# A change to a kernel

A Trainium2 kernel in raw Bass. Each change is traced through the code before it is run; then its result is given, and at the end why.

## The inputs

From the reference program:

~~~python
D_MODEL = 1024
BATCH = 1
SEQ = 512
DEPTH = 2
N_A = DEPTH // 2
N_B = DEPTH - N_A
POOL_WINDOWS = (2, 4, 8, 16)
N_POOL_GROUPS = len(POOL_WINDOWS)
GROUP_CH = D_MODEL // N_POOL_GROUPS
HEAD_DIM = 64
N_Q_HEADS = D_MODEL // HEAD_DIM
N_KV_HEADS = 4
Q_PER_KV = N_Q_HEADS // N_KV_HEADS
WINDOW = 128
BLOCK = 128
ROPE_THETA = 10000.0
ATTN_SCALE = 1.0 / math.sqrt(HEAD_DIM)
NEG_INF = -1e30
D_FF = 2816
CONV_WIDTH = 3
RMS_EPS = 1e-6
N_MIXERS = 2
N_A_LAYERS = (DEPTH + 1) // 2
N_B_LAYERS = DEPTH // 2
NORM_EPS = 1e-5
D_FF_2 = 4 * D_MODEL
N_MOD = 6
S5_WIDTH = D_MODEL
S5_GROUP = 16
S5_GROUPS = S5_WIDTH // S5_GROUP
S5_STATE = 64
S5_CHUNK = 128
S5_DT_MIN = 0.001
S5_DT_MAX = 0.1
M2_D_INNER = 2 * D_MODEL
M2_HEADDIM = 64
M2_HEADS = M2_D_INNER // M2_HEADDIM
M2_GROUPS = 4
M2_HPG = M2_HEADS // M2_GROUPS
M2_STATE = 128
M2_CONV = 4
M2_CHUNK = 128
M2_CONV_DIM = M2_D_INNER + 2 * M2_GROUPS * M2_STATE
M2_IN_DIM = M2_D_INNER + M2_CONV_DIM + M2_HEADS
M2_DT_MIN = 0.001
def setup_inputs(seed=0):
    out = dict(first_inputs(seed))
    for name, value in second_inputs(seed + 1).items():
        if name != "x":
            out[name + "_2"] = value
    return out
def setup_inputs(seed=0):
    import zlib
    import numpy as np
    out = dict(_drawn_inputs(seed))
    spreads = {}
    factors = {'ffn_conv_b': 3.481,
     'norm_mix_g_2': 5.718,
     'norm_mlp_g_2': 3.869,
     's5_lambda_re_2': 64.0,
     's5_lambda_im_2': 64.0,
     's5_log_dt_2': 64.0,
     's5_b_re_2': 64.0,
     's5_b_im_2': 64.0,
     's5_c_re_2': 64.0,
     's5_c_im_2': 64.0,
     's5_b_glu_2': 8.0,
     'm2_conv_b_2': 43.194,
     'm2_d_2': 52.16,
     'm2_norm_g_2': 25.917}
    for name, (base, spread) in spreads.items():
        noise = np.random.default_rng([zlib.crc32(name.encode()), seed]).standard_normal(out[name].shape)
        drawn = base * np.exp(spread * noise) if base else spread * noise
        out[name] = jnp.asarray(drawn.astype(out[name].dtype))
    for name, factor in factors.items():
        out[name] = (out[name] * factor).astype(out[name].dtype)
    return out
~~~

## The kernel

This version passes the check below. Parts that the changes do not touch are left out, as marked.

~~~python
from contextlib import ExitStack, contextmanager
import numpy as np
import concourse.bass as bass
from concourse import mybir
P = 128
T = 512
D = 1024
DC = D // P
FF = 2816
FC = FF // P
FH = FC // 2
MC = 4 * D // P
MH = MC // 2
DI = 2 * D
ZC = DI // P
XC = (DI + 2 * 4 * P) // P
NH2 = DI // 64
NB = T // P
# ... lines 19 to 21 left out
NEG = -1e30
# ... lines 23 to 49 left out
for _name, _cols in [
# ... lines 51 to 54 left out
    ("m2_conv_b", XC), ("m2_d", ZC), ("m2_norm", ZC), ("dt_bias", 1), ("a_log", 1), ("sinks", 16),
# ... lines 56 to 62 left out
TWO_PI_C = 2 * np.pi - TWO_PI_A - TWO_PI_B
MAGIC = 1.5 * 2 ** 23
UPPER = 2 * P + 64 + 4 * P
# ... lines 66 to 69 left out
    def after(self, k=1):
# ... lines 71 to 84 left out
def build(nc, weights, ada, vecs, consts, x_in, pos_in, s5_b, s5_c, out, stop=None):
    f32, f32r, i32 = mybir.dt.float32, mybir.dt.float32r, mybir.dt.int32
    ALU, ACT, AX = mybir.AluOpType, mybir.ActivationFunctionType, mybir.AxisListType
    ADD, SUB, MUL, MAX = ALU.add, ALU.subtract, ALU.mult, ALU.max
    at = [16512]
    def place(name, cols, dt=f32, offset=None):
        if offset is None:
            offset, at[0] = at[0], at[0] + (cols * 4 + 31) // 32 * 32
        return nc.alloc_sbuf_tensor_at(name, [P, cols], dt, offset=offset)
    KB = 1024
# ... lines 95 to 104 left out
    tg, tv, gl = place("tg", 2 * T), place("tv", 2 * T), place("gl", 2 * T)
    sq, sqsum, rstd = place("sq", 2 * T), place("sqsum", T), place("rstd", T)
# ... lines 107 to 109 left out
    ident, perm, ones = place("ident", P), place("perm", P), place("ones", P)
    at[0] = (at[0] + 31) // 32 * 32
    W0 = at[0]
    assert W0 + 5 * KB + 512 <= 229344, W0
    ada_w, ada_acc = place("ada_w", TILE, offset=A0 + 56 * KB), place("ada_acc", 2 * P, offset=W0 + 2 * KB)
    PW = 16 + T
    hp = place("pool_h", DC * PW, offset=A0)
    win = [place("pool_s0", 2 * PW, offset=H0), place("pool_s1", 2 * PW, offset=H0 + 5 * KB)]
    edge = place("pool_edge", 4 * 16, offset=H0 + 12 * KB)
    dd_hi, dd_lo = place("pool_d_hi", DC * T, f32r, offset=A0 + 20 * KB), place("pool_d_lo", DC * T, f32r, offset=A0 + 40 * KB)
    cosT, sinT = place("cos", T, offset=A0 + 16 * KB), place("sin", T, offset=A0 + 18 * KB)
    kdup = place("kdup", 4 * (P + T), offset=A0 + 20 * KB)
    posi = place("posi", T, i32, offset=W0 + 3 * KB)
    v_tok = place("v_tok", (NB + 1) * 256, offset=A0 + 48 * KB)
    s_sb = place("s_sb", 2 * 1024, offset=A0)
    p_t = place("p_t", 2 * 1024, offset=A0 + 8 * KB)
    masks = place("masks", 4 * P, offset=W0)
    mx = place("mx", 6 * 8, offset=W0 + 5 * KB)
    q = f
    cos5, sin5, turn5 = (place(n, 32 * P, offset=A0 + 16 * KB * k) for k, n in enumerate(("cos5", "sin5", "turn5")))
    b_raw, b_bar = place("b_raw", 2048, offset=A0 + 48 * KB), place("b_bar", 2048, offset=A0 + 56 * KB)
    b_tmp = turn5[:, 0:1024]
    b_t = b_raw
    c_mat = place("c_mat", 3072, offset=S0)
    small = place("small", 32 * 32, offset=W0)
    w5 = [[place(f"s5_w{u}{k}", T, offset=H0 + (4 * u + k) * 2 * KB) for k in range(4)] for u in range(2)]
    p5 = [[place(f"s5_p{u}{k}", T, offset=(H0 + (8 + 4 * u + k) * 2 * KB)) for k in range(4)] for u in range(2)]
    ub = sq
    bu5 = [place(f"s5_bu{u}", 2 * T, offset=A0 + (36 + 4 * u) * KB) for u in range(2)]
    g5 = [[place(f"s5_g{u}{k}", T, offset=A0 + (32 + 12 * u + 2 * k) * KB) for k in range(2)] for u in range(2)]
    zt, xbc = place("zt", ZC * T, offset=A0), place("xbc", XC * T, offset=A0 + 32 * KB)
    xdt, xdtd = place("xdt", NB * T, offset=H0), place("xdtd", NB * T, offset=H0 + 8 * KB)
    prev = place("prev", 3 * T, offset=H0 + 16 * KB)
# ... lines 143 to 150 stand in the diff
    acs_t, dt_t, decay, diag = (sq[:, k * P:(k + 1) * P] for k in range(4))
    ps = nc.psum_tensor("ps", [P, 8 * T], f32).__enter__()
    def bank(b, cols=T, p0=0, p1=P, off=0):
        return ps[p0:p1, b * T + off:b * T + off + cols]
    NORM, MOD = 4, 5
    def v(name, col=0, p=P):
        a, n = VECS[name]
        if isinstance(col, int):
            assert col < n
            return vec[0:p, a + col:a + col + 1]
        return vec[0:p, bass.ds(col + a, 1)]
# ... lines 162 to 164 left out
    def chunk(t, c, n=1):
        return t[:, c * T:(c + n) * T] if isinstance(c, int) else t[:, bass.ds(c * T, n * T)]
    def as3(ap, a):
        return ap.rearrange("p (a b) -> p a b", a=a)
    sems = {}
    def sem(name):
        if name not in sems:
            sems[name] = nc.semaphore(name).__enter__()
        return sems[name]
# ... lines 174 to 201 left out
    def _(sp):
# ... lines 203 to 205 left out
        sp.dma_start(edge[:, :], consts[:, 2 * P:2 * P + 64]).then_inc(sem("edge_landed"), 16)
# ... lines 207 to 212 left out
        for name, tiles, width, _ in phases:
# ... lines 214 to 223 left out
            if name == "pool":
                sp.dma_start(ident[:, :], consts[:, 0:P]).then_inc(sem("ident_landed"), 16)
                sp.dma_start(perm[:, :], consts[:, P:2 * P]).then_inc(sem("perm_landed"), 16)
                sp.dma_start(masks[:, :], consts[:, 2 * P + 64:UPPER]).then_inc(sem("masks_landed"), 16)
# ... lines 228 to 237 left out
    def _(pe):
# ... lines 239 to 288 left out
        def norm_sum_matmul():
# ... lines 290 to 293 left out
            nc.tensor.matmul(bank(NORM), ones[:, :], sqsum[:, :], start=True, stop=True).then_inc(norm_sum, 1)
# ... lines 295 to 305 left out
        def rope_pair():
            for s in range(2):
                pe.wait_ge(sem("qraw"), C["qraw"].after())
                nc.tensor.matmul(bank(6 + s), perm[:, :], chunk(tg, s), start=True, stop=True).then_inc(sem("rot"), 1)
# ... lines 310 to 312 left out
        for grp in range(4):
# ... lines 314 to 332 left out
        for k_ in ("act", "dve"):
            pe.wait_ge(acc_free[k_], freed[k_]["kproj"])
# ... lines 335 to 338 left out
        for n in range(NB):
# ... lines 340 to 348 left out
        pe.wait_ge(sem("ident_landed"), 16)
        pe.wait_ge(sem("rope_done"), 10)
        pe.wait_ge(sem("k_copied"), 2)
        UNITS = 4 * NB
        def scores(i):
# ... lines 354 to 356 left out
            for hh in range(4):
                h = 4 * gkv + hh
                p0, c0, k0 = 64 * (h % 2), (h // 2) * T + n * P, gkv * (P + T) + n * P
                last = nc.tensor.matmul(bank(hh % 2, 256, off=256 * (hh // 2)), q[p0:p0 + 64, c0:c0 + P],
                                        kdup[p0:p0 + 64, k0:k0 + 256], start=True, stop=True)
# ... lines 362 to 364 left out
        for i in range(UNITS):
# ... lines 366 to 370 left out
            for kb_ in range(2):
                for hh in range(4):
                    o = (i % 2) * 1024 + hh * 256 + kb_ * P
                    last = nc.tensor.transpose(bank(2 + kb_, P, off=hh * P), s_sb[:, o:o + P], ident[:, :])
# ... lines 375 to 381 left out
            for par in range(2):
                for kb_ in range(2):
                    o, v0 = (i % 2) * 1024 + kb_ * 512 + par * 256, (n + kb_) * 256 + gkv * 64
                    last = nc.tensor.matmul(as3(bank(6, 256, 64 * par, 64 * par + 64), 2), v_tok[:, v0:v0 + 64],
                                            as3(p_t[:, o:o + 256], 2), start=(kb_ == 0), stop=(kb_ == 1))
# ... lines 387 to 397 left out
        for half in range(2):
            pe.wait_ge(sem("b_bar_done"), half + 1)
            for j in range(DC):
                last = nc.tensor.transpose(bank(6 + j // 4, P, off=(j % 4) * P),
                                           b_bar[:, half * 1024 + j * P:half * 1024 + (j + 1) * P], ident[:, :])
            last.then_inc(sem("b_t_psum"), 1)
            pe.wait_ge(sem("b_t_done"), half + 1)
        for k_ in ("act", "dve"):
            pe.wait_ge(acc_free[k_], freed[k_]["s5_glu"])
        pe.wait_ge(sem("c_ready"), 1)
        S = {"bu": Count(1), "ub": Count(), "h": Count(), "y": Count(2)}
        def inputs5(j):
# ... lines 410 to 412 left out
            for i in range(4):
                rhs = ub[32 * i:32 * i + 32, j * P:(j + 1) * P]
                for half in range(2):
                    last = nc.tensor.matmul(bank(i, P, off=half * P),
# ... lines 417 to 437 left out
        with rounds(pe, NB - 1, *[(c, DC) for c in S.values()]):
# ... lines 439 to 455 left out
        for k_ in ("act", "dve"):
            pe.wait_ge(acc_free[k_], freed[k_]["m2_dt"])
        linear_tile("m2_dt", DC, 1, h_hi, h_lo, h_ready, 56)
        pe.wait_ge(sem("dt_copied"), 1)
        phase("m2_z", DC, 2, h_hi, h_lo, h_ready, 56)
        pe.wait_ge(sem("acs_done"), 1)
        for k_, row in enumerate((acs_row, dt_row)):
            for c in range(NB):
                last = nc.tensor.transpose(bank(6, 32, off=k_ * P + c * 32), row[0:32, c * P:(c + 1) * P], ident[0:32, 0:32])
# ... lines 465 to 470 stand in the diff
        pe.wait_ge(sem("cdec_done"), 1)
        for grp in range(4):
            Bf, Cf = 16 + grp, 20 + grp
            blk = lambda ch, c: xbc[:, ch * T + c * P:ch * T + (c + 1) * P]
            for c in range(NB):
                for q_ in range(4):
                    last = nc.tensor.transpose(bank(c, P, off=q_ * P), blk(4 * grp + q_, c), ident[:, :])
# ... lines 478 to 480 left out
            for c in range(NB - 1):
                last = nc.tensor.transpose(bank(4, P, off=c * P), blk(Bf, c), ident[:, :])
            last.then_inc(sem("bt_done"), 1)
            for c in range(NB):
                last = nc.tensor.matmul(bank(5, P, off=c * P), blk(Bf, c), blk(Cf, c), start=True, stop=True)
            last.then_inc(sem("cb_done"), 1)
            pe.wait_ge(sem("bt_copied"), grp + 1)
            for c in range(NB - 1):
                pe.wait_ge(sem("xdtd_done"), 3 * grp + c + 1)
                nc.tensor.matmul(bank((6, 7, 4)[c]), b_tok[:, c * P:(c + 1) * P], xdtd[:, c * T:(c + 1) * T],
# ... lines 491 to 507 stand in the diff
                        pe.wait_ge(sem("y_summed"), pair - 1)
                    for c in range(1, NB):
# ... lines 510 to 525 stand in the diff
                pe.wait_ge(sem("gsq_done"), 4 * grp + q_ + 1)
                last = nc.tensor.matmul(bank(4), ones[:, :], chunk(ea, q_ % 2), start=(q_ == 0), stop=(q_ == 3))
                last.then_inc(sem("gsum_done"), 1)
        phase("m2_out", ZC, 1, a_hi, a_lo, sem("y_split"), 0)
        norm_sum_matmul()
        if stop == "x7":
            return
        mlp(1)
    @block.scalar
    def _(act):
# ... lines 536 to 538 left out
        def split_hi():
# ... lines 540 to 545 left out
            nc.scalar.activation(w_hi[:, u * TILE:(u + 1) * TILE], raw[:, u * TILE:(u + 1) * TILE],
                                 ACT.Copy).then_inc(w_hi_done, 1)
# ... lines 548 to 577 left out
        def split_norm(dst, shift=None):
            for c in range(DC):
                act.wait_ge(hf_done, C["hf"].after())
                b = 0.0 if shift is None else shift(c)
                nc.scalar.activation(chunk(dst, c), chunk(tg, c % 2), ACT.Identity, bias=b).then_inc(h_hi_done, 1)
# ... lines 583 to 591 left out
        for c in range(DC):
            act.wait_ge(sem("pool_df"), c + 1)
            nc.scalar.activation(chunk(dd_hi, c), chunk(f, c), ACT.Copy).then_inc(sem("pool_dhi"), 1)
        norm_start()
        for grp in range(4):
# ... lines 597 to 599 left out
            for m in range(2):
                ins = nc.scalar.activation(chunk(f, 2 * grp + m), bank(2 * (grp % 2) + m), ACT.Identity,
                                           scale=v("pool_scale", 2 * grp + m))
            ins.then_inc(pool_out, 1)
# ... lines 604 to 611 left out
        def ffn(layer):
            wcol, bcol = 3 * 2 * FC * layer, 2 * FC * layer
            hidden = Count()
            def conv_glu(u):
                j = hidden.now()
                for m, t in ((0, tg), (1, tv)):
# ... lines 618 to 622 left out
                nc.scalar.activation(chunk(gl, u), chunk(tg, u), ACT.Gelu_apprx_tanh).then_inc(gelu_done, 1)
                act.wait_ge(prod_done, C["prod"].after())
                nc.scalar.activation(chunk(a_hi, slot.now()), chunk(gl, u), ACT.Copy).then_inc(a_hi_done, 1)
# ... lines 626 to 628 left out
            def copy_out(u):
                nc.scalar.activation(chunk(f, out_chunk.now()), bank(2 * u), ACT.Copy).then_inc(acc_free["act"], 1)
# ... lines 631 to 658 left out
        def copy_raw(u):
            for m in range(2):
                act.wait_ge(rope_done, C["qraw"].now())
                nc.scalar.activation(chunk(tg, m), bank(2 * u + m), ACT.Copy).then_inc(qraw, 1)
# ... lines 663 to 666 left out
        for m in range(2):
            nc.scalar.activation(chunk(tg, m), bank(2 * (g.n % 2) + m), ACT.Copy).then_inc(qraw, 1)
        for m in range(2):
            act.wait_ge(rope_done, m + 1)
            for half in range(2):
                dst0 = (2 * m + half) * (P + T) + P
                for to in range(2):
                    ins = nc.scalar.activation(kdup[64 * to:64 * to + 64, dst0:dst0 + T],
                                               sq[64 * half:64 * half + 64, m * T:(m + 1) * T], ACT.Copy)
            ins.then_inc(sem("k_copied"), 1)
# ... lines 677 to 679 left out
        for n in range(NB):
            ins = nc.scalar.activation(v_tok[:, (n + 1) * 256:(n + 2) * 256], bank(n, 256), ACT.Copy)
        ins.then_inc(sem("v_copied"), 1)
# ... lines 683 to 685 left out
        def exps(i):
            b = (i % 2) * 24
            act.wait_ge(sem("nm_ready"), i + 1)
            for hh in range(4):
                o = (i % 2) * 1024 + hh * 256
                nc.scalar.activation(s_sb[:, o:o + 256], s_sb[:, o:o + 256], ACT.Exp,
                                     bias=mx[:, b + 4 + hh:b + 5 + hh], accum_out=mx[:, b + 12 + hh:b + 13 + hh])
            nc.scalar.activation(mx[:, b + 16:b + 20], mx[:, b + 8:b + 12], ACT.Exp).then_inc(sem("exp_done"), 1)
        exps(0)
        for i in range(4 * NB):
# ... lines 696 to 699 left out
            nc.scalar.activation(p_t[:, (i % 2) * 1024:(i % 2) * 1024 + 512], bank(2), ACT.Copy).then_inc(sem("pt_a"), 1)
            if i + 1 < 4 * NB:
                exps(i + 1)
            act.wait_ge(sem("o_done"), i + 1)
            nc.scalar.activation(as3(h_hi[:, :], DC)[:, 2 * gkv:2 * gkv + 2, n * P:(n + 1) * P],
                                 as3(bank(6, 256), 2), ACT.Copy).then_inc(sem("o_hi"), 1)
        o_chunk = Count()
        def copy_f(u):
            for m in range(2):
                square(bank(2 * u + m), m)
            for m in range(2):
                ins = nc.scalar.activation(chunk(f, o_chunk.now() + m), bank(2 * u + m), ACT.Copy)
            ins.then_inc(acc_free["act"], 1)
# ... lines 713 to 727 left out
        def copy_u(u):
            for m in range(2):
                ins = nc.scalar.activation(chunk(f, u_chunk.now() + m), bank(2 * u + m), ACT.Copy)
            ins.then_inc(acc_free["act"], 1)
            u_chunk.after(2)
        u_chunk = Count()
        nc.scalar.activation(sv(0), vs("log_dt", 0, 32), ACT.Exp).then_inc(sem("s5_dt"), 1)
        act.wait_ge(sem("s5_angles"), 1)
        nc.scalar.activation(sv(6), sv(1), ACT.Exp)
# ... lines 737 to 743 left out
        for half in range(2):
            act.wait_ge(sem("b_t_psum"), half + 1)
            nc.scalar.activation(b_t[:, half * 1024:(half + 1) * 1024], ps[:, 6 * T:8 * T], ACT.Copy).then_inc(sem("b_t_done"), 1)
        S = {"done": Count(), "used": Count(2)}
        act.wait_ge(sem("turns_used"), 1)
        nc.scalar.activation(as3(ub[:, :], DC), as3(f[:, :], DC)[:, :, 0:P], ACT.Copy).then_inc(sem("ub_ready"), DC)
        def block5(b):
            for j in range(DC):
# ... lines 752 to 754 left out
                nc.scalar.activation(as3(bu5[j % 2][:, :], 4), as3(ps[:, 0:4 * T], 4)[:, :, 0:2 * P],
                                     ACT.Copy).then_inc(sem("bu_copied"), 1)
                if b is not None:
                    nc.scalar.activation(ub[:, j * P:(j + 1) * P], f[:, bass.ds(b * P + (j * T + P), P)],
                                         ACT.Copy).then_inc(sem("ub_ready"), 1)
        with rounds(act, NB - 1, *[(c, DC) for c in S.values()]) as b:
            block5(b)
        block5(None)
        act.wait_ge(sem("y5_read"), NB * DC + 2)
        for c in range(DC):
# ... lines 765 to 768 left out
            nc.scalar.activation(chunk(h_hi, c), chunk(gl, c % 2), ACT.Copy).then_inc(h_hi_done, 1)
        oc, xw = Count(), Count(freed["dve"]["s5_glu"])
        def glu(u):
            j = oc.now()
            nc.scalar.activation(chunk(tg, u), bank(2 * u), ACT.Identity, bias=v("b_glu", j)).then_inc(sem("glu_pre"), 1)
# ... lines 774 to 783 left out
        def mlp(layer):
            ar = Count(4 * FH + 2 * MH * layer)
            rsq = Count(2 * MH * layer)
            def relu(u):
                act.wait_ge(a_ready, ar.now(2))
                nc.scalar.activation(chunk(tg, u), bank(2 * u), ACT.Relu)
                nc.scalar.activation(chunk(tv, u), bank(2 * u + 1), ACT.Relu).then_inc(acc_free["act"], 1)
                for t in (tg, tv):
                    act.wait_ge(sem("relu_sq"), rsq.after())
                    nc.scalar.activation(chunk(a_hi, hc.now()), chunk(t, u), ACT.Copy).then_inc(a_hi_done, 1)
# ... lines 794 to 819 left out
        nc.scalar.activation(tg[0:32, 0:T], bank(2 * (g.n % 2), T, 0, 32), ACT.Identity, bias=v("dt_bias", 0, 32)).then_inc(sem("dt_copied"), 1)
        nc.scalar.activation(small32, v("a_log", 0, 32), ACT.Exp).then_inc(sem("a_exp"), 1)
        g.after()
        act.wait_ge(sem("dt_abs"), 1)
        nc.scalar.activation(tg[0:32, T:2 * T], gl[0:32, 0:T], ACT.Exp, scale=-1.0).then_inc(sem("dt_exp"), 1)
        act.wait_ge(sem("dt_onep"), 1)
        nc.scalar.activation(tv[0:32, 0:T], tv[0:32, T:2 * T], ACT.Ln).then_inc(sem("dt_ln"), 1)
        zc = Count()
        def silu_z(u):
            nc.scalar.activation(chunk(zt, zc.now()), bank(2 * u), ACT.Silu).then_inc(sem("xbc_done"), 1)
            nc.scalar.activation(chunk(zt, zc.now() + 1), bank(2 * u + 1), ACT.Silu).then_inc(acc_free["act"], 1)
# ... lines 831 to 837 stand in the diff
        nc.scalar.activation(decay, decay, ACT.Exp)
        nc.scalar.activation(cdec[:, :], bank(7, P), ACT.Exp, scale=float(D)).then_inc(sem("cdec_done"), 1)
        xc, xd, fd, gc = Count(), Count(ZC // 2), Count(freed["dve"]["m2_xbc"]), Count(2 * FH * 2)
        def conv_silu(u):
            act.wait_ge(sem("xbc_done"), xd.now(2))
            for m, t in ((0, tg), (1, tv)):
                nc.scalar.activation(chunk(t, u), bank(2 * u + m), ACT.Identity, scale=v("m2_conv_w", xc.now() + (3 * XC + m)),
                                     bias=v("m2_conv_b", xc.now() + m)).then_inc(conv_pre, 1)
            split_hi()
            act.wait_ge(gate_conv, gc.after())
            nc.scalar.activation(chunk(xbc, xc.now()), chunk(tg, u), ACT.Silu).then_inc(sem("xbc_done"), 1)
            act.wait_ge(acc_free["dve"], fd.after())
            nc.scalar.activation(chunk(xbc, xc.now() + 1), chunk(tv, u), ACT.Silu).then_inc(sem("xbc_done"), 1)
            xc.after(2)
            xd.after(2)
        tiles("m2_xbc", conv_silu, (xc, 2), (xd, 2), (fd, 1), (gc, 1), splits=True)
# ... lines 854 to 868 stand in the diff
                    act.wait_ge(sem("y_summed"), 4 * (grp + 1))
                else:
                    act.wait_ge(sem("gsum_done"), 4 * grp + q_ - 1)
                nc.scalar.activation(chunk(ea, q_ % 2), chunk(yg, q_), ACT.Square).then_inc(sem("gsq_done"), 1)
            act.wait_ge(sem("gsum_done"), 4 * (grp + 1))
            nc.scalar.activation(rstd[:, :], bank(4), ACT.Sqrt, bias=EPS_B, scale=D / 512.0).then_inc(sem("gstd_done"), 1)
            for q_ in range(4):
                act.wait_ge(sem("y_normed"), 4 * grp + q_ + 1)
                nc.scalar.activation(chunk(a_hi, 4 * grp + q_), chunk(yg, q_), ACT.Copy).then_inc(sem("y_hi"), 1)
# ... lines 878 to 890 left out
    def _(dve):
        g, split = Count(), Count()
        C = {k: Count() for k in ("norm", "step", "hi", "lo", "conv", "a_hi", "x", "qraw", "ada", "landed")}
        def mark(ins):
            ins.then_inc(dve_step, 1)
            return C["step"].after()
        def split_lo():
# ... lines 898 to 901 left out
            o = slice(u * TILE, (u + 1) * TILE)
            nc.vector.tensor_tensor(w_lo[:, o], raw[:, o], w_hi[:, o].bitcast(f32), SUB).then_inc(w_split, 1)
        def ada_product():
            dve.wait_ge(ada_landed, C["landed"].after(16))
            dve.wait_ge(ada_used, C["ada"].after())
            for i in range(2 * DC):
                k, o = i // 2, slice(i % 2 * P, i % 2 * P + P)
                w, c = ada_w[:, k * 2 * P + i % 2 * P:k * 2 * P + i % 2 * P + P], cond[:, k:k + 1]
                if k == 0:
                    ins = nc.vector.tensor_scalar(ada_acc[:, o], w, c, None, MUL)
                else:
                    dve.wait_ge(dve_step, C["step"].now(1))
                    ins = nc.vector.scalar_tensor_tensor(ada_acc[:, o], w, c, ada_acc[:, o], MUL, ADD)
                if i < 2 * DC - 1:
                    mark(ins)
            ins.then_inc(ada_summed, 1)
# ... lines 918 to 940 left out
        def norm_x(gains, dst_hi, dst_lo, shift=None):
            def lo(c):
                dve.wait_ge(h_hi_done, C["hi"].after())
                C["lo"].after()
                args = (chunk(dst_lo, c), chunk(tg, c % 2))
                if shift is None:
                    ins = nc.vector.tensor_tensor(*args, chunk(dst_hi, c).bitcast(f32), SUB)
                else:
                    ins = nc.vector.scalar_tensor_tensor(*args, shift(c), chunk(dst_hi, c).bitcast(f32), ADD, SUB)
                ins.then_inc(h_ready, 1)
            for c in range(DC):
                dve.wait_ge(h_ready, C["lo"].now())
                nc.vector.scalar_tensor_tensor(chunk(tg, c % 2), chunk(x, c), gains(c), rstd[:, :],
# ... lines 954 to 970 left out
        hp3 = as3(hp[:, :], DC)
# ... lines 972 to 975 left out
        w3 = [as3(w[:, :], 2) for w in win]
        def pool_lo(grp):
            for c in (2 * grp, 2 * grp + 1):
                dve.wait_ge(sem("pool_dhi"), c + 1)
                nc.vector.tensor_tensor(chunk(dd_lo, c), chunk(f, c), chunk(dd_hi, c).bitcast(f32), SUB).then_inc(pool_d, 1)
        for grp in range(4):
# ... lines 982 to 991 left out
            e = edge[:, grp * 16:(grp + 1) * 16].rearrange("p (o a) -> p o a", o=1).broadcast_to([P, 2, 16])
            last = mark(nc.vector.tensor_tensor(src[:, :, 16:32], src[:, :, 16:32], e, MUL))
            dve.wait_ge(dve_step, last)
            for k in range(2):
                nc.vector.scalar_tensor_tensor(chunk(f, 2 * grp + k), src[:, k, 16:], 1.0 / w, hp3[:, 2 * grp + k, 16:],
                                               MUL, SUB).then_inc(sem("pool_df"), 1)
# ... lines 998 to 1010 left out
        def ffn(layer):
            wcol = 3 * 2 * FC * layer
            hidden = Count()
            def conv_glu(u):
                j = hidden.now()
                for s in (1, 2):
                    for m, t in ((0, tg), (1, tv)):
# ... lines 1018 to 1021 left out
                        ins = nc.vector.scalar_tensor_tensor(
                            t[:, u * T + s:(u + 1) * T], ps[:, (2 * u + m) * T:(2 * u + m) * T + T - s],
                            v("conv_w", j + (wcol + (2 - s) * 2 * FC + m * FC)), t[:, u * T + s:(u + 1) * T], MUL, ADD)
                        if s == 1:
                            mark(ins)
                        else:
                            ins.then_inc(gate_conv if m == 0 else acc_free["dve"], 1)
                split_lo()
                dve.wait_ge(a_hi_done, C["a_hi"].after())
                nc.vector.tensor_tensor(chunk(a_lo, slot.now()), chunk(gl, u), chunk(a_hi, slot.now()).bitcast(f32),
                                        SUB).then_inc(a_ready, 1)
# ... lines 1033 to 1057 left out
        def chain(ins):
            dve.wait_ge(dve_step, mark(ins))
# ... lines 1060 to 1087 left out
        def soften(i):
# ... lines 1089 to 1094 left out
            nc.vector.scalar_tensor_tensor(sb4, as3(ps[:, 0:1024], 4), 0.125, mask4, MUL, ADD).then_inc(sem("s_read"), 1)
# ... lines 1096 to 1109 left out
        def output_lo(i):
# ... lines 1111 to 1113 left out
            nc.vector.tensor_tensor(as3(h_lo[:, :], DC)[dst], as3(bank(6, 256), 2), as3(h_hi[:, :], DC)[dst].bitcast(f32),
                                    SUB).then_inc(sem("o_split"), 1)
# ... lines 1116 to 1171 left out
        TS(12, sv(6), 1.0, 3e38, SUB, ALU.min)
        TT(13, sv(1), sv(4), ALU.is_equal)
        TT(11, sv(11), sv(12), SUB)
# ... lines 1175 to 1192 left out
        TT(16, sv(16), sv(17), SUB)
        TT(16, sv(16), sv(14), MUL)
        dve.wait_ge(sem("b_landed"), 16)
        wide = lambda k: sv(k).rearrange("p (a o) -> p a o", o=1).broadcast_to([P, 32, 32])
        t3 = lambda ap: as3(ap, 32)
        br, bi_ = t3(b_raw[:, 0:1024]), t3(b_raw[:, 1024:2048])
        for half, (x_, y_, op) in enumerate(((br, bi_, SUB), (bi_, br, ADD))):
# ... lines 1200 to 1204 left out
        tok = vs("tok", 0, P).rearrange("p (o t) -> p o t", o=1).broadcast_to([P, 32, P])
        phi = sv(10).rearrange("p (a o) -> p a o", o=1).broadcast_to([P, 32, P])
        chain(nc.vector.tensor_tensor(as3(turn5[:, :], 32), tok, phi, MUL))
        chain(nc.vector.tensor_scalar(cos5[:, :], turn5[:, :], MAGIC, MAGIC, ADD, SUB))
        nc.vector.tensor_tensor(turn5[:, :], turn5[:, :], cos5[:, :], SUB).then_inc(sem("turns_done"), 1)
# ... lines 1210 to 1214 left out
        S = {"bu": Count(1), "v": Count(), "scan": Count(1), "carry": Count(2), "y": Count(2)}
        cs = lambda t, j: as3(t[:, j * T:(j + 1) * T], 4)
        def rotate_in(j):
            w = [as3(t[:, :], 4) for t in w5[j % 2]]
            b4 = as3(bu5[j % 2][:, :], 4)
# ... lines 1220 to 1225 left out
        def scan(j):
            dve.wait_ge(sem("carry"), S["carry"].now(1))
            S["carry"].after()
            for half in range(2):
                dve.wait_ge(sem("v_ready"), S["v"].after())
                for i in range(4):
                    s_ = 4 * j + i
                    ins = nc.vector.tensor_tensor_scan(
                        g5[j % 2][half][:, i * P:(i + 1) * P], sv(6)[:, s_:s_ + 1].broadcast_to([P, P]),
                        w5[j % 2][2 * half][:, i * P:(i + 1) * P], sv(18 + half)[:, s_:s_ + 1], MUL, ADD)
            ins.then_inc(sem("scanned"), 1)
# ... lines 1237 to 1257 left out
        with rounds(dve, NB - 1, *[(c, DC * (2 if k == "v" else 1)) for k, c in S.items()]) as b:
            block5(b, True)
        block5(NB - 1, False)
        dve.wait_ge(sem("carry"), 2 + DC * NB)
        for c in range(DC):
            dve.wait_ge(h_hi_done, C["hi"].after())
            C["lo"].after()
            nc.vector.tensor_tensor(chunk(h_lo, c), chunk(gl, c % 2), chunk(h_hi, c).bitcast(f32), SUB).then_inc(h_ready, 1)
        oc, gp_ = Count(), Count()
        def glu(u):
            dve.wait_ge(sem("glu_pre"), gp_.after(2))
            chain(nc.vector.tensor_tensor(chunk(tg, u), chunk(tg, u), chunk(tv, u), MUL))
            xx = chunk(x, oc.now())
            nc.vector.scalar_tensor_tensor(xx, chunk(tg, u), mod[:, bass.ds(oc.now() + 16, 1)], xx, MUL, ADD).then_inc(acc_free["dve"], 1)
# ... lines 1272 to 1277 left out
        def mlp(layer):
            fa = Count(freed["act"][f"mlp{layer}_in_a"])
            def squared(u):
                dve.wait_ge(acc_free["act"], fa.after())
                for t in (tg, tv):
                    nc.vector.tensor_tensor(chunk(t, u), chunk(t, u), chunk(t, u), MUL).then_inc(sem("relu_sq"), 1)
                for t in (tg, tv):
                    dve.wait_ge(a_hi_done, C["a_hi"].after())
                    nc.vector.tensor_tensor(chunk(a_lo, hc.now()), chunk(t, u), chunk(a_hi, hc.now()).bitcast(f32), SUB).then_inc(a_ready, 1)
# ... lines 1287 to 1304 left out
        r32 = slice(0, 32)
        V, E_, L, W_, Ab = tg[r32, 0:T], tg[r32, T:2 * T], tv[r32, 0:T], tv[r32, T:2 * T], gl[r32, 0:T]
# ... lines 1307 to 1314 left out
        chain(nc.vector.tensor_scalar(W_, W_, 1.0, None, SUB))
# ... lines 1316 to 1320 left out
        chain(nc.vector.tensor_tensor(L, L, W_, MUL))
        chain(nc.vector.scalar_tensor_tensor(dt_row[r32, :], V, 0.0, L, MAX, ADD))
        dve.wait_ge(sem("a_exp"), 1)
        chain(nc.vector.tensor_scalar(Ab, dt_row[r32, :], small32, -1.0, MUL, MUL))
        for c in range(NB):
            o = slice(c * P, (c + 1) * P)
            chain(nc.vector.tensor_tensor_scan(acs_row[r32, o], one_col[r32, :].broadcast_to([32, P]), Ab[:, o], 0.0, MUL, ADD))
        for c in range(NB):
# ... lines 1329 to 1334 stand in the diff
        xc = Count()
        def conv4(u):
            for s in (1, 2, 3):
                for m, t in ((0, tg), (1, tv)):
                    if s == 1:
                        dve.wait_ge(conv_pre, C["conv"].after())
                    else:
                        dve.wait_ge(dve_step, C["step"].now(0 if s == 3 and m else 1))
                    ins = nc.vector.scalar_tensor_tensor(
                        t[:, u * T + s:(u + 1) * T], ps[:, (2 * u + m) * T:(2 * u + m) * T + T - s],
                        v("m2_conv_w", xc.now() + ((3 - s) * XC + m)), t[:, u * T + s:(u + 1) * T], MUL, ADD)
                    if s < 3:
                        mark(ins)
                    else:
                        ins.then_inc(gate_conv if m == 0 else acc_free["dve"], 1)
            split_lo()
# ... lines 1351 to 1365 stand in the diff
                if c == 0:
                    nc.vector.tensor_copy(dst, bank(6)).then_inc(sem("prev_done"), 1)
                else:
                    dve.wait_ge(sem("prev_done"), 3 * grp + c)
                    h8 = cdec[:, c * 32 + 8 * grp:c * 32 + 8 * grp + 8].rearrange("p (a o) -> p a o", o=1).broadcast_to([P, 8, 64])
                    chain(nc.vector.tensor_tensor(as3(ytmp[:, :], 8), as3(prev[:, (c - 1) * T:c * T], 8), h8, MUL))
                    nc.vector.tensor_tensor(dst, ytmp[:, :], bank((6, 7, 4)[c]), ADD).then_inc(sem("prev_done"), 1)
# ... lines 1373 to 1401 stand in the diff
                n = 4 * grp + q_
                nc.vector.scalar_tensor_tensor(chunk(yg, q_), chunk(yg, q_), v("m2_norm", n), rstd[:, :], MUL, MUL).then_inc(sem("y_normed"), 1)
            for q_ in range(4):
                n = 4 * grp + q_
                dve.wait_ge(sem("y_hi"), n + 1)
                nc.vector.tensor_tensor(chunk(a_lo, n), chunk(yg, q_), chunk(a_hi, n).bitcast(f32), SUB).then_inc(sem("y_split"), 1)
        oc = Count()
# ... lines 1409 to 1423 left out
    def _(gp):
# ... lines 1425 to 1427 left out
        def norm_adds(loads=0):
# ... lines 1429 to 1431 left out
            gp.memset(sqsum[:, :], 0.0).then_inc(sq_added, 1)
            for c in range(DC):
                gp.wait_ge(sq_ready, DC * n + c + 1)
                gp.wait_ge(sq_added, 9 * n + c + 1)
                gp.tensor_tensor(sqsum[:, :], sqsum[:, :], chunk(sq, c % 2), ADD).then_inc(sq_added, 1)
# ... lines 1437 to 1446 left out
        gp.memset(as3(hp[:, :], DC)[:, :, 0:16], 0.0)
        gp.memset(as3(win[0][:, :], 2)[:, :, 0:16], 0.0)
        gp.memset(as3(win[1][:, :], 2)[:, :, 0:16], 0.0).then_inc(sem("pads_zero"), 1)
# ... lines 1450 to 1481 left out
        kd3 = as3(kdup[:, :], 4)
# ... lines 1483 to 1512 left out
        S = {"in": Count(), "used": Count(2), "scan": Count(1), "dve": Count(), "y": Count(2), "gp": Count()}
        def add_inputs(j):
# ... lines 1515 to 1518 left out
            gp.tensor_tensor(w[2][:, :], w[2][:, :], w[3][:, :], SUB).then_inc(sem("v_ready"), 1)
        def rotate_out(j):
# ... lines 1521 to 1528 left out
            for half, op in enumerate((SUB, ADD)):
                ends = [as3(pp[2 * half + k][:, :], 4)[:, :, P - 1:P] for k in range(2)]
                dst = small[:, (18 + half) * 32 + 4 * j:(18 + half) * 32 + 4 * j + 4].rearrange("p (a o) -> p a o", o=1)
                ins = gp.tensor_tensor(dst, *ends, op)
            ins.then_inc(sem("carry"), 1)
# ... lines 1534 to 1538 left out
        add_inputs(0)
        with rounds(gp, NB - 1, *[(c, DC) for c in S.values()]):
            block5(True)
        block5(False)
        norm_adds()
        if stop == "x5":
            return
        norm_adds()
# ... lines 1547 to 1571 stand in the diff
        norm_adds()
    block.__exit__(None, None, None)
def _col_blocks(w, rows, cols):
    w = w.reshape(w.shape[0] // P, P, w.shape[1] // P, P)
    return w[rows][:, :, cols].transpose(1, 2, 0, 3).reshape(P, -1)
def pack_weights(i):
    w = np.zeros((NT, P, TILE), np.float32)
    at = [0]
# ... lines 1580 to 1610 left out
    dt_cols = np.zeros((D, P), np.float32)
# ... lines 1612 to 1619 left out
def pack_vecs(i):
    o = np.zeros((P, NV), np.float32)
# ... lines 1622 to 1624 left out
    feat = lambda a: np.asarray(a, np.float32).reshape(-1, P).T
# ... lines 1626 to 1633 left out
    put("log_dt", feat(np.repeat(i["s5_log_dt_2"][0], 64)))
    put("m2_d", feat(np.repeat(i["m2_d_2"][0], 64)))
    put("dt_bias", i["m2_dt_bias_2"][0][:, None])
    put("a_log", i["m2_a_log_2"][0][:, None])
    put("sinks", np.broadcast_to(i["sinks"][0].reshape(4, 2, 2).transpose(0, 2, 1).reshape(1, 16), (P, 16)))
    freq = 1.0 / (np.float32(10000.0) ** (np.arange(0, 64, 2, dtype=np.float32) / np.float32(64)))
    put("inv_freq", np.tile(freq.astype(np.float32), 4)[:, None])
    put("rope_sign", np.where(np.arange(P) % 64 < 32, -1.0, 1.0)[:, None])
    put("tok", np.broadcast_to(np.arange(1, P + 1, dtype=np.float32)[None], (P, P)))
    return o
def shape_constants():
    p = np.arange(P)
    swap = np.zeros((P, P), np.float32)
    swap[(p // 64) * 64 + (p + 32) % 64, p] = 1.0
    edge = np.ones((4, 16), np.float32)
    for g, w in enumerate((2, 4, 8, 16)):
        edge[g] = w / np.minimum(np.arange(1, 17), w)
    qi, kj = p[:, None], np.arange(256)[None]
# ... lines 1652 to 1658 stand in the diff
    i = {k: np.asarray(a) for k, a in inputs.items()}
    f = lambda a: np.ascontiguousarray(a, dtype=a.dtype)
    ada = i["ada_w_2"].reshape(2, DC, P, ADA // 2, 2, P).transpose(0, 3, 2, 1, 4, 5).reshape(ADA_TILES * P, TILE)
    b = np.zeros((2, 2, 64, 32, 32), np.float32)
    c = np.zeros((2, 2, 64, 32, 32), np.float32)
    for n, part in enumerate(("re", "im")):
        bb = i[f"s5_b_{part}_2"][0].reshape(32, 2, 64, 16)
        cc = i[f"s5_c_{part}_2"][0].transpose(0, 2, 1).reshape(32, 2, 64, 16)
# ... lines 1667 to 1669 left out
    lay = lambda a: np.ascontiguousarray(a.reshape(2, P, 1024).transpose(1, 0, 2).reshape(P, 2048))
    return {
        "weights": pack_weights(i), "ada": f(ada), "vecs": pack_vecs(i), "consts": shape_constants(),
        "x_in": f(i["x"][0].T.reshape(DC, P, T).transpose(1, 0, 2).reshape(P, DC * T)),
        "pos_in": f(np.broadcast_to(i["positions"][0][None], (P, T)).astype(np.int32)),
        "s5_b": lay(b), "s5_c": lay(c),
    }
def kernel(**inputs):
# ... lines 1678 to 1680 left out
    ins = arrays(inputs)
    aps = {k: nc.dram_tensor(f"{k}_dram", a.shape, mybir.dt.from_np(a.dtype), kind="ExternalInput").ap()
           for k, a in ins.items()}
    out = nc.dram_tensor("out_dram", (P, DC * T), mybir.dt.float32, kind="ExternalOutput").ap()
    build(nc, **aps, out=out)
    r = run_bass_kernel_spmd(nc, [{f"{k}_dram": a for k, a in ins.items()}], core_ids=[0])
    y = r.results[0]["out_dram"]
    return np.ascontiguousarray(y.reshape(P, DC, T).transpose(2, 1, 0).reshape(1, T, D))
~~~

## The check

Each version is built for the chip and then run in the instruction-level simulator with its race detector on. The run must end, and the outputs must be finite and agree with the reference within bounds. A version can fail by a data race, a semaphore race, a deadlock, NaN or inf, wrong values, a read of memory that it has not written, or a refusal by the build. The simulator fills memory that was never written with NaN and refuses most reads of bytes that still belong to an earlier tile. The race detector takes semaphore waits and drains, with what follows from them, as order. Queue order serves between TensorE's matmuls and transposes, except in the row-tile case below; on another engine it does not order a compute instruction's write after an earlier compute instruction's read, whatever the distance. It also counts as data races, when nothing orders them, two engines on one PSUM bank and 32-partition quadrant, reads included; two matmuls from different row tiles of one tiling mode into one bank and quadrant; and two Pool instructions in which different Q7 cores both read or both write the same 16 partitions, the cores being counted from each operand's start partition. A wait on an engine's compute instruction covers its earlier compute instructions. Most reads of SBUF or PSUM bytes last written under another tensor's name are refused, padding included.

## Change 1, to the kernel above

~~~diff
--- before.py
+++ after.py
@@ -143,8 +143,11 @@
     b_tok, cbm = place("b_tok", T, offset=H0 + 22 * KB), place("cbm", T, offset=H0 + 24 * KB)
     ea, ytmp = place("ea", 2 * T, offset=H0 + 26 * KB), place("ytmp", T, offset=H0 + 30 * KB)
     yg = place("yg", 4 * T, offset=S0 + 4 * KB)
-    acs_row, ea_row = place("acs_row", T, offset=W0), place("ea_row", T, offset=W0 + 2 * KB)
-    cdec, upper = place("cdec", P, offset=W0 + 4 * KB), place("upper", P, offset=W0 + 4 * KB + 512)
+    acs_row, acs_hi = place("acs_row", T, offset=W0), place("acs_hi", T, f32r, offset=W0 + 2 * KB)
+    acs_lo = place("acs_lo", T, f32r, offset=W0)
+    ident_r = place("ident_r", 32, f32r, offset=W0 + 5 * KB + 64)
+    cdec, causal = place("cdec", P, offset=W0 + 4 * KB), place("causal", P, offset=W0 + 4 * KB + 512)
+    lmat = [tg[:, 0:T], tg[:, T:2 * T], sqsum[:, :]]
     one_col = place("one_col", 1, offset=W0 + 5 * KB)
     small32 = place("a_exp_col", 1, offset=W0 + 5 * KB + 32)[0:32, :]
     dt_row = place("dt_row", T, offset=S0 + 10 * KB)
@@ -465,6 +468,7 @@
         last.then_inc(sem("rows_t"), 1)
         nc.tensor.matmul(bank(7, P), ones[0:32, :], diag[0:32, :], start=True, stop=True).then_inc(sem("alast_done"), 1)
         phase("m2_xbc", DC, 2, h_hi, h_lo, h_ready, 56)
+        pe.wait_ge(sem("acs_split"), 1)
         for k_ in ("act", "dve"):
             pe.wait_ge(acc_free[k_], freed[k_]["m2_out"])
         pe.wait_ge(sem("xbc_done"), ZC // 2 + XC)
@@ -491,17 +495,18 @@
                                  start=True, stop=True).then_inc(sem("st_done"), 1)
             pe.wait_ge(sem("xdt_done"), NB * (grp + 1))
             pe.wait_ge(sem("prev_done"), 3 * (grp + 1))
-            pe.wait_ge(sem("cb_masked"), grp + 1)
+            pe.wait_ge(sem("cb_copied"), grp + 1)
             def spread(hh):
                 n = 8 * grp + hh
                 if hh >= 2:
                     pe.wait_ge(sem("diff_done"), n - 1)
-                nc.tensor.matmul(bank(hh % 2), ident[0:32, n:n + 1].broadcast_to([32, P]), acs_row[0:32, :],
-                                 start=True, stop=True).then_inc(sem("bc_done"), 1)
+                    pe.wait_ge(sem("ea_done"), n - 1)
+                pick = ident_r[0:32, n:n + 1].broadcast_to([32, P])
+                nc.tensor.matmul(bank(hh % 2), pick, acs_hi[0:32, :], start=True, stop=False)
+                nc.tensor.matmul(bank(hh % 2), pick, acs_lo[0:32, :], start=False, stop=True).then_inc(sem("bc_done"), 1)
             spread(0)
+            spread(1)
             for hh in range(8):
-                if hh < 7:
-                    spread(hh + 1)
                 n, pair, q_ = 8 * grp + hh, 4 * grp + hh // 2, hh // 2
                 if hh % 2 == 0:
                     if q_ >= 2:
@@ -510,16 +515,14 @@
                         last = nc.tensor.matmul(bank(4 + q_ % 2, P, off=c * P), prev[:, (c - 1) * T + q_ * P:(c - 1) * T + (q_ + 1) * P],
                                                 blk(Cf, c), start=True, stop=True)
                     last.then_inc(sem("off_done"), 1)
-                    for k_ in range(2):
-                        last = nc.tensor.matmul(bank(6 + q_ % 2, T, 64 * k_, 64 * k_ + 64), ident[0:32, n + k_:n + k_ + 1].broadcast_to([32, 64]),
-                                                ea_row[0:32, :], start=True, stop=True)
-                    last.then_inc(sem("ea_done"), 1)
+                if hh < 6:
+                    spread(hh + 2)
                 pe.wait_ge(sem("m_ready"), n + 1)
                 p0 = 64 * (hh % 2)
                 for c in range(NB):
                     last = nc.tensor.matmul(bank(2 + q_ % 2, P, p0, p0 + 64, off=c * P),
                                             xdt[:, c * T + hh * 64:c * T + (hh + 1) * 64],
-                                            tg[:, (hh % 2) * T + c * P:(hh % 2) * T + (c + 1) * P], start=True, stop=True)
+                                            lmat[n % 3][:, c * P:(c + 1) * P], start=True, stop=True)
                 last.then_inc(sem("yd_done"), 1)
             pe.wait_ge(sem("y_summed"), 4 * (grp + 1))
             for q_ in range(4):
@@ -831,7 +834,9 @@
             zc.after(2)
         tiles("m2_z", silu_z, (zc, 2))
         act.wait_ge(sem("acs_done"), 1)
-        nc.scalar.activation(ea_row[0:32, :], acs_row[0:32, :], ACT.Exp)
+        act.wait_ge(sem("ident_landed"), 16)
+        nc.scalar.activation(ident_r[0:32, :], ident[0:32, 0:32], ACT.Copy)
+        nc.scalar.activation(acs_hi[0:32, :], acs_row[0:32, :], ACT.Copy).then_inc(sem("acs_hi_done"), 1)
         act.wait_ge(sem("rows_t"), 1)
         nc.scalar.activation(sq[:, 0:256], bank(6, 256), ACT.Copy).then_inc(sem("rows_copied"), 1)
         act.wait_ge(sem("decay_arg"), 1)
@@ -854,15 +859,20 @@
         for grp in range(4):
             act.wait_ge(sem("bt_done"), grp + 1)
             nc.scalar.activation(b_tok[:, 0:384], bank(4, 384), ACT.Copy).then_inc(sem("bt_copied"), 1)
+            act.wait_ge(sem("cb_done"), grp + 1)
+            if grp:
+                act.wait_ge(sem("m_ready"), 8 * grp)
+                act.wait_ge(sem("gsum_done"), 4 * grp)
+            nc.scalar.activation(cbm[:, :], bank(5), ACT.Copy).then_inc(sem("cb_copied"), 1)
             for hh in range(8):
-                n, pair = 8 * grp + hh, 4 * grp + hh // 2
-                if hh % 2 == 0:
-                    act.wait_ge(sem("ea_done"), pair + 1)
-                    if grp and hh == 0:
-                        act.wait_ge(sem("gsum_done"), 4 * grp)
-                    nc.scalar.activation(chunk(ea, (hh // 2) % 2), bank(6 + (hh // 2) % 2), ACT.Copy).then_inc(sem("ea_copied"), 1)
-                act.wait_ge(sem("min_done"), n + 1)
-                nc.scalar.activation(chunk(tg, hh % 2), chunk(tg, hh % 2), ACT.Exp).then_inc(sem("exp2_done"), 1)
+                n, pair, q_ = 8 * grp + hh, 4 * grp + hh // 2, hh // 2
+                p0 = 64 * (hh % 2)
+                act.wait_ge(sem("diff_done"), n + 1)
+                nc.scalar.activation(lmat[n % 3], lmat[n % 3], ACT.Exp).then_inc(sem("exp2_done"), 1)
+                if q_ >= 2 and hh % 2 == 0:
+                    act.wait_ge(sem("y_summed"), pair - 1)
+                nc.scalar.activation(ea[p0:p0 + 64, (q_ % 2) * T:(q_ % 2 + 1) * T], bank(hh % 2, T, p0, p0 + 64),
+                                     ACT.Exp).then_inc(sem("ea_done"), 1)
             for q_ in range(4):
                 act.wait_ge(sem("gated"), 4 * grp + q_ + 1)
                 if q_ < 2:
@@ -1329,6 +1339,9 @@
             ins = nc.vector.tensor_scalar(diag[r32, c * 32:(c + 1) * 32], ident[r32, 0:32], acs_row[r32, (c + 1) * P - 1:(c + 1) * P], None, MUL)
         ins.then_inc(sem("acs_done"), 1)
         tiles("m2_z", nothing)
+        dve.wait_ge(sem("acs_hi_done"), 1)
+        dve.wait_ge(sem("rows_t"), 1)
+        nc.vector.tensor_tensor(acs_lo[r32, :], acs_row[r32, :], acs_hi[r32, :].bitcast(f32), SUB).then_inc(sem("acs_split"), 1)
         dve.wait_ge(sem("rows_copied"), 1)
         dve.wait_ge(sem("alast_done"), 1)
         nc.vector.scalar_tensor_tensor(decay, bank(7, P), float(D), acs_t, MUL, SUB).then_inc(sem("decay_arg"), 1)
@@ -1351,15 +1364,16 @@
             xc.after(2)
         tiles("m2_xbc", conv4, (xc, 2), (C["conv"], 2), (C["step"], 4), splits=True)
         dve.wait_ge(sem("cdec_done"), 1)
-        dve.wait_ge(sem("upper_landed"), 16)
+        dve.wait_ge(sem("causal_landed"), 16)
         for grp in range(4):
             for c in range(NB):
                 dve.wait_ge(sem("xt_done"), 4 * grp + c + 1)
                 d8 = dt_t[:, c * 32 + 8 * grp:c * 32 + 8 * grp + 8].rearrange("p (a o) -> p a o", o=1).broadcast_to([P, 8, 64])
                 nc.vector.tensor_tensor(as3(xdt[:, c * T:(c + 1) * T], 8), as3(bank(c), 8), d8, MUL).then_inc(sem("xdt_done"), 1)
-            dve.wait_ge(sem("cb_done"), grp + 1)
-            up = upper[:, :].rearrange("p (o k) -> p o k", o=1).broadcast_to([P, NB, P])
-            nc.vector.tensor_tensor(as3(cbm[:, :], NB), as3(bank(5), NB), up, MUL).then_inc(sem("cb_masked"), 1)
+            for c in range(NB - 1):
+                dve.wait_ge(sem("xdt_done"), 4 * grp + c + 1)
+                d8 = decay[:, c * 32 + 8 * grp:c * 32 + 8 * grp + 8].rearrange("p (a o) -> p a o", o=1).broadcast_to([P, 8, 64])
+                nc.vector.tensor_tensor(as3(xdtd[:, c * T:(c + 1) * T], 8), as3(xdt[:, c * T:(c + 1) * T], 8), d8, MUL).then_inc(sem("xdtd_done"), 1)
             for c in range(NB - 1):
                 dve.wait_ge(sem("st_done"), 3 * grp + c + 1)
                 dst = prev[:, c * T:(c + 1) * T]
@@ -1373,29 +1387,37 @@
             def differ(hh):
                 n = 8 * grp + hh
                 dve.wait_ge(sem("bc_done"), n + 1)
-                if n >= 2:
-                    dve.wait_ge(sem("yd_done"), n - 1)
-                a_s = as3(acs_t, NB)[:, :, n:n + 1].broadcast_to([P, NB, P])
-                nc.vector.tensor_tensor(as3(chunk(tg, hh % 2), NB), as3(bank(hh % 2), NB), a_s, SUB).then_inc(sem("diff_done"), 1)
+                if n >= 3:
+                    dve.wait_ge(sem("yd_done"), n - 2)
+                for c in range(NB):
+                    o = slice(c * P, (c + 1) * P)
+                    ins = nc.vector.scalar_tensor_tensor(lmat[n % 3][:, o], bank(hh % 2, P, off=c * P), acs_t[:, c * 32 + n:c * 32 + n + 1],
+                                                         causal[:, :], SUB, ALU.min)
+                ins.then_inc(sem("diff_done"), 1)
+            def sum_y(q_):
+                pair = 4 * grp + q_
+                dve.wait_ge(sem("off_done"), pair + 1)
+                dve.wait_ge(sem("ea_done"), 2 * pair + 2)
+                chain(nc.vector.tensor_tensor(ytmp[:, P:], bank(4 + q_ % 2, T - P, off=P), ea[:, (q_ % 2) * T + P:(q_ % 2 + 1) * T], MUL))
+                dve.wait_ge(sem("yd_done"), 2 * pair + 2)
+                if grp:
+                    dve.wait_ge(sem("y_split"), 4 * (grp - 1) + q_ + 1)
+                chain(nc.vector.scalar_tensor_tensor(chunk(yg, q_), chunk(xbc, pair), v("m2_d", pair), bank(2 + q_ % 2), MUL, ADD))
+                yy = yg[:, q_ * T + P:(q_ + 1) * T]
+                nc.vector.tensor_tensor(yy, yy, ytmp[:, P:], ADD).then_inc(sem("y_summed"), 1)
+                dve.wait_ge(sem("y_summed"), pair + 1)
             differ(0)
+            differ(1)
+            dve.wait_ge(sem("cb_copied"), grp + 1)
             for hh in range(8):
-                n, q_ = 8 * grp + hh, hh // 2
-                pair = 4 * grp + q_
-                if hh < 7:
-                    differ(hh + 1)
+                n = 8 * grp + hh
                 dve.wait_ge(sem("exp2_done"), n + 1)
-                nc.vector.tensor_tensor(chunk(tg, hh % 2), chunk(tg, hh % 2), cbm[:, :], MUL).then_inc(sem("m_ready"), 1)
-                if hh % 2:
-                    dve.wait_ge(sem("off_done"), pair + 1)
-                    dve.wait_ge(sem("ea_copied"), pair + 1)
-                    chain(nc.vector.tensor_tensor(ytmp[:, P:], bank(4 + q_ % 2, T - P, off=P), ea[:, (q_ % 2) * T + P:(q_ % 2 + 1) * T], MUL))
-                    dve.wait_ge(sem("yd_done"), n + 1)
-                    if grp:
-                        dve.wait_ge(sem("y_split"), 4 * (grp - 1) + q_ + 1)
-                    chain(nc.vector.scalar_tensor_tensor(chunk(yg, q_), chunk(xbc, pair), v("m2_d", pair), bank(2 + q_ % 2), MUL, ADD))
-                    yy = yg[:, q_ * T + P:(q_ + 1) * T]
-                    nc.vector.tensor_tensor(yy, yy, ytmp[:, P:], ADD).then_inc(sem("y_summed"), 1)
-                    dve.wait_ge(sem("y_summed"), pair + 1)
+                nc.vector.tensor_tensor(lmat[n % 3], lmat[n % 3], cbm[:, :], MUL).then_inc(sem("m_ready"), 1)
+                if hh < 6:
+                    differ(hh + 2)
+                if hh % 2 == 0 and hh:
+                    sum_y(hh // 2 - 1)
+            sum_y(3)
             dve.wait_ge(sem("gstd_done"), grp + 1)
             chain(nc.vector.reciprocal(rstd[:, :], rstd[:, :]))
             for q_ in range(4):
@@ -1547,25 +1569,14 @@
         if stop == "x6":
             return
         gp.wait_ge(h_ready, 64)
-        gp.dma_start(upper[:, :], consts[:, UPPER:UPPER + P]).then_inc(sem("upper_landed"), 16)
-        gp.wait_ge(sem("upper_landed"), 16)
-        gp.wait_ge(sem("cdec_done"), 1)
+        gp.dma_start(causal[:, :], consts[:, UPPER:UPPER + P]).then_inc(sem("causal_landed"), 16)
         def gate(grp, q_):
             n = 4 * grp + q_
             gp.wait_ge(sem("y_summed"), n + 1)
             gp.tensor_tensor(chunk(yg, q_), chunk(yg, q_), chunk(zt, n), MUL).then_inc(sem("gated"), 1)
         for grp in range(4):
-            for c in range(NB - 1):
-                gp.wait_ge(sem("xdt_done"), 4 * grp + c + 1)
-                d8 = decay[:, c * 32 + 8 * grp:c * 32 + 8 * grp + 8].rearrange("p (a o) -> p a o", o=1).broadcast_to([P, 8, 64])
-                gp.tensor_tensor(as3(xdtd[:, c * T:(c + 1) * T], 8), as3(xdt[:, c * T:(c + 1) * T], 8), d8, MUL).then_inc(sem("xdtd_done"), 1)
-            for hh in range(8):
-                n, q_ = 8 * grp + hh, hh // 2
-                gp.wait_ge(sem("diff_done"), n + 1)
-                gp.tensor_scalar(chunk(tg, hh % 2), chunk(tg, hh % 2), 0.0, None, ALU.min).then_inc(sem("min_done"), 1)
-                if hh % 2 == 0 and hh:
-                    gate(grp, q_ - 1)
-            gate(grp, 3)
+            for q_ in range(4):
+                gate(grp, q_)
         norm_adds()
         if stop == "x7":
             return
@@ -1652,7 +1663,7 @@
     rel = P + qi - kj
     valid = (rel >= 0) & (rel < P)
     masks = [np.where(valid & (n * P + kj - P >= 0), 0.0, NEG) for n in (0, 1)]
-    upper = (p[None] >= p[:, None]).astype(np.float32)
+    upper = np.where(p[None] >= p[:, None], 0.0, NEG)
     return np.concatenate([np.eye(P), swap, np.broadcast_to(edge.reshape(1, -1), (P, 64))] + masks + [upper],
                           axis=1).astype(np.float32)
 def arrays(inputs):
~~~

### Trace

1. Hunks in order.
 - Placement: `acs_hi` (f32r) at W0+2 KB, `acs_lo` (f32r) at W0 over `acs_row`, `ident_r` at W0+5 KB+64, `causal` replacing `upper`, and `lmat` as two `tg` halves plus `sqsum`.
 - PE: wait on `acs_split`; `cb_copied`; `spread` becomes two f32r matmuls into bank hh%2, issued two heads ahead; the `ea` matmuls in banks 6/7 go; the moving operand is `lmat[n % 3]`.
 - ACT: writes `ident_r`, `acs_hi`, `cbm` from bank 5, Exp of `lmat`, Exp of bank hh%2 into `ea`.
 - DVE: writes `acs_lo`; takes `xdtd`; `differ` fuses subtract and min; `sum_y` is separate and later.
 - Pool: causal DMA and gates only. Host: the 0/1 mask becomes 0/NEG.

2. Space and names. `ident_r` is 32*4 = 128 bytes, from W0+5 KB+64 to +192. `one_col` starts at +0 and `small32` at +32, each under 32 bytes, so nothing overlaps. The assert covers W0+5 KB+512. `mx` used those bytes in attention only, and every new read is under `ident_r` after ACT's copy. The new tensors add no space.

3. Does writing `acs_lo` over `acs_row` race with a reader? Readers of `acs_row` are DVE's `diag`, PE's row transposes and ACT's `acs_hi` copy. DVE waits `acs_hi_done` 1 and `rows_t` 1. ACT's copy waited `acs_done`, which the last `diag` increments, so DVE's own reads are ordered too. The subtraction is elementwise in place. No printed line reads `acs_row` afterwards. PE waits `acs_split`, which implies `acs_hi_done`, and that covers the earlier `ident_r` copy. All three operands are written as f32r by compute instructions on partitions 0..31, the range read. No deadlock: `acs_done` comes before DVE's `tiles("m2_z", nothing)`, and `rows_t` needs only that and the PE phase.

4. The spread pair. The first matmul is `start=True, stop=False`, the second `start=False, stop=True`, adjacent in one bank with the same 128 output partitions and the same K = 32 row tile, so nothing clears the bits between. The Trainium skill's PSUM page says a matmul without `first_mm` adds where the bit is set. The sum hi+lo times an exact identity restores acs nearly to fp32. The stationary step 0 lies within the column-step range on the TensorE page; whether f32r adds another limit the Trainium skill does not say.

5. Banks 0 and 1 now have two readers, DVE and ACT. Could they collide? ACT waits `diff_done` n+1, raised by the fourth `differ` instruction, before its Exp of that bank. PE's rewrite for head n waits `diff_done` n-1 and `ea_done` n-1: head 2 needs 1 and 1, head 6 needs 5 and 5, which is head n-2 finished. At a group's start, hh 0 and 1 have no such wait, and the transposes also rewrite banks 0..3. PE earlier waited `y_summed` 4*(grp+1), and `sum_y(3)` waited `ea_done` 2*pair+2, which is 8 in group 0. That closes both readers.

6. Other banks. Bank 5 goes from PE `cb` to ACT after `cb_done`; the first `off` matmul into it (q_=1) follows `cb_copied`. Bank 4 for q_=0 follows `prev_done` 3*(grp+1). Banks 2/3 and 4/5 are reused at q_=2 after `y_summed` pair-1, so pair-2 was read. Whether lines 478 to 480 guard bank 4 against the Sqrt read is unseen, and the diff does not alter them.

7. `lmat` slots. Head 3 reuses slot 0 and waits `yd_done` 1; head 8 reuses slot 2 and waits 6, head 5's matmuls. Exp waits `diff_done`, the multiply waits `exp2_done`, PE waits `m_ready`. Is `sqsum` free? The x6 norm consumed it before `h_ready` 64, behind the matmuls this section follows. The next user is Pool's memset in the norm after the gates; `gate(3,3)` waits `y_summed` 16, and DVE by then waited `yd_done` 32, past head 29, the last in slot 2. All access is under its own name.

8. Deadlock, first group. DVE makes differ 0 and 1. At PE hh=0, `off` 0 and spread(2), needing `ea_done` 1; ACT gives it after `diff_done` 1. DVE hh=0 raises `m_ready` 1, then differ(2) needs `bc_done` 3, already issued by PE before its `m_ready` wait. Middle: DVE hh=2 runs differ(4), needing `bc_done` 5 (spread(4) at PE hh=2: diff 3, ea 3) and `yd_done` 2, then `sum_y(0)` needing ea 2, yd 2, off 1. ACT at hh=4 raises `exp2_done` 5 before waiting `y_summed` 1, available. PE hh=6 and ACT hh=6 want `y_summed` 2, raised by DVE at hh=4, needing yd 4. Last: `sum_y(3)` wants off 4, ea 8, yd 8; PE's last yd needs `m_ready` 8, before it. No cycle.

9. `ea` and `cbm`. ACT's new `cbm` write waits `m_ready` 8*grp (old readers) and `cb_done`. `gsum_done` 4*grp frees both `ea` chunks from PE. For q_>=2 `y_summed` pair-1 frees a chunk from DVE; Squares wait `y_summed` 4*(grp+1). Values: bank hh%2 has acs of head n on every partition, so rows p0..p0+63 of the Exp are the former `ea` values.

10. DVE additions. `xdtd` reads `decay` after `cdec_done`, which follows its Exp on ACT, and reads `xdt` after `xdt_done`. Its slots were freed by the previous group's `st_done`. Counts remain 3 per group. `ytmp` is reread by the last `prev` add and rewritten in `sum_y(0)`: `bc_done` follows PE's `prev_done` wait, so that write-after-read is ordered. `differ` has one PSUM tensor, an SBUF scalar and SBUF `causal`, all legal and starting at partition 0.

11. Mask. (bc - acs_t) min 0 where column >= row, else -1e30; Exp gives 0 there, and unmasked finite `cbm` times 0 is 0. DVE waits `causal_landed` 16. Column c*32+n matches the transposes at `off=k_ * P + c * 32`.

12. Pool. Removing its waits on `cdec_done` leaves gates guarded by `y_summed`, which follows PE's `xbc_done` wait and so the z Silus. Each semaphore that the change adds or moves has one incrementing engine.

13. No fault found. The riskiest new access is ACT reading bank hh%2 beside DVE, closed by `act.wait_ge(sem("diff_done"), n + 1)` and PE's `ea_done` wait. What remains is an unseen f32r operand rule. The forecast is a pass.

Verdict before the run: it passes the check (chance of passing: 84 in 100).

### Result

The version passed the check.

## Why change 1 passed

A near version failed with a data race:

~~~text
PsumBankConflict: PSUM bank conflict (core 0): Activation READ(ps) and the earlier DVE READ(ps) both use PSUM bank 0, partitions 0-31, and nothing orders them: the earlier instruction is DVE instruction #2319 and engine Activation is only synchronized with DVE instructions through #2315.
[cut]
~~~

From that version to this one:

~~~diff
--- before.py
+++ after.py
@@ -868,11 +868,10 @@
                 n, pair, q_ = 8 * grp + hh, 4 * grp + hh // 2, hh // 2
                 p0 = 64 * (hh % 2)
-                act.wait_ge(sem("bc_done"), n + 1)
+                act.wait_ge(sem("diff_done"), n + 1)
+                nc.scalar.activation(lmat[n % 3], lmat[n % 3], ACT.Exp).then_inc(sem("exp2_done"), 1)
                 if q_ >= 2 and hh % 2 == 0:
                     act.wait_ge(sem("y_summed"), pair - 1)
                 nc.scalar.activation(ea[p0:p0 + 64, (q_ % 2) * T:(q_ % 2 + 1) * T], bank(hh % 2, T, p0, p0 + 64),
                                      ACT.Exp).then_inc(sem("ea_done"), 1)
-                act.wait_ge(sem("diff_done"), n + 1)
-                nc.scalar.activation(lmat[n % 3], lmat[n % 3], ACT.Exp).then_inc(sem("exp2_done"), 1)
             for q_ in range(4):
                 act.wait_ge(sem("gated"), 4 * grp + q_ + 1)
~~~

The riskiest place is PSUM banks 0 and 1. Each head's broadcast row there now has two readers on different engines: DVE in `differ`, through `bank(hh % 2, P, off=c * P)`, and ACT, which takes its Exp into `ea` from `bank(hh % 2, T, p0, p0 + 64)`. The rule, stated in the check and on the PSUM skill page, is that two engines on one bank and quadrant conflict, reads included.

In this version `act.wait_ge(sem("diff_done"), n + 1)` comes before the bank read. `diff_done` is raised by the last of `differ`'s four instructions, and a wait on an instruction covers the earlier ones, so DVE has left the bank.

At the first four heads of a group the near version waited only `bc_done` before that read, which says that PE has written the bank, and took `diff_done` after it. Its message shows the consequence: an Activation read and a DVE read of bank 0, with ACT synchronized through DVE #2315 and the DVE read being #2319. The four-instruction gap is likely one head's `differ`.

PE's rewrite is held by `diff_done` and `ea_done` at `n - 1` inside a group, and across groups by `y_summed`, since `sum_y(3)` waits `ea_done`.

On a chip. No chip run of this version is shown, and a pass in the simulator leaves that open.

The trace in hindsight. The forecast was right. Step 5 decided it: it asked whether DVE and ACT could collide in banks 0 and 1 and closed that with the `diff_done` wait, the line whose late position failed the near version. Step 9's "`gsum_done` 4*grp frees both `ea` chunks from PE" holds, because each group adds four increments. The pass settles, for the build and the simulator, step 4's doubt about an f32r limit on the broadcast stationary operand, and step 13's remainder. Step 6 left bank 4's guard to left-out lines. Step 7's account of when the x6 norm last used `sqsum` also rests partly on lines not printed.

To carry over. When a change gives a PSUM bank and quadrant a second reader on another engine, check that semaphore waits or drains, or what follows from them, put the later read after the earlier reader's last instruction; when both read what one matmul wrote, a wait on that matmul alone leaves the two reads unordered.
